# A change to a kernel

A Trainium2 kernel in Tile. Each change is traced through the code before it is run; then its result is given, and at the end why.

## The inputs

From the reference program:

~~~python
D_MODEL = 2048
BATCH = 1
SEQ = 256
DEPTH = 2
DEC_BATCH = 8
DEC_SEQ = 4
PAST_LEN = 2048
PAGE_SIZE = 128
S5_WIDTH = D_MODEL // 2
CONV_WIDTH = D_MODEL - S5_WIDTH
S5_GROUP_CH = 16
S5_GROUPS = S5_WIDTH // S5_GROUP_CH
S5_STATE = 64
IN_COLS = S5_WIDTH + 2 * CONV_WIDTH
CONV_K = 31
D_FF = (11 * D_MODEL) // 4
FFN_K = 3
PE_DIM = 256
LN_EPS = 1e-5
DT_MIN = 1e-3
DT_MAX = 1e-1
ALPHA = (2.0 * DEPTH) ** 0.25
BETA = (8.0 * DEPTH) ** -0.25
kernel_name = "hymba_s5_conformer_convffn_deepnorm_step"
~~~

The reference program's inputs, by name, type and shape:

~~~text
x_prompt: float32 [1, 256, 2048]
x_sample: float32 [8, 4, 2048]
state_s5_re: float32 [2, 8, 64, 64]
state_s5_im: float32 [2, 8, 64, 64]
cache_conv: float32 [2, 8, 30, 1024]
cache_ffn_conv: float32 [2, 8, 2, 11264]
p_prompt: float32 [2, 1, 256, 256]
p_sample: float32 [2, 8, 4, 256]
w_in: float32 [2, 2048, 3072]
s5_lam_re: float32 [2, 64, 64]
s5_lam_im: float32 [2, 64, 64]
s5_log_dt: float32 [2, 64]
s5_b_re: float32 [2, 64, 64, 16]
s5_b_im: float32 [2, 64, 64, 16]
s5_c_re: float32 [2, 64, 16, 64]
s5_c_im: float32 [2, 64, 16, 64]
s5_d: float32 [2, 64, 16]
s5_w_glu: float32 [2, 1024, 1024]
conv_w: float32 [2, 31, 1024]
conv_b: float32 [2, 1024]
conv_ln_g: float32 [2, 1024]
conv_ln_b: float32 [2, 1024]
w_out: float32 [2, 2048, 2048]
ln1_g: float32 [2, 2048]
ln1_b: float32 [2, 2048]
ffn_w_up: float32 [2, 2048, 11264]
ffn_conv_w: float32 [2, 3, 11264]
ffn_conv_b: float32 [2, 11264]
ffn_w_down: float32 [2, 5632, 2048]
ln2_g: float32 [2, 2048]
ln2_b: float32 [2, 2048]
pe_w: float32 [2, 256, 2048]
pe_w_gate: float32 [2, 2048, 2048]
ln3_g: float32 [2, 2048]
ln3_b: float32 [2, 2048]
~~~

## The kernel

This version passes the check below. Parts that the changes do not touch are left out, as marked.

~~~python
from contextlib import ExitStack
import concourse.bass as bass
import concourse.tile as tile
from concourse import mybir
from concourse.masks import make_identity
F32 = mybir.dt.float32
F32R = mybir.dt.float32r
I32 = mybir.dt.int32
AF = mybir.ActivationFunctionType
OP = mybir.AluOpType
P = 128
DM = 2048
KD = DM // P
SEQ = 256
NB = 8
NT = 4
TOK = SEQ + NB * NT
DEPTH = 2
GROUPS = 64
ST = 64
CIN = 16
NPAIR = GROUPS // 2
S5C = 8
CVC = 8
CK = 31
FF = 44
FH = (15, 15, 14)
PEK = 2
EPS = 1e-5
ALPHA = (2.0 * DEPTH) ** 0.25
CW = 30 + SEQ + 1
CS = CK - 1 + NT + 1
CBW = CW + NB * CS
STW = CBW - 3
EW = 2 + SEQ + NB * 6
TG = TOK // 3
STEP = 4
NCH = TOK // STEP
UB = 8
SB = 8
SPLIT_AHEAD = 2
# ... lines 42 to 56 stand in the diff
B_LAG = 6000.0
M0_LAG = 8000.0
L0_LAG = 4000.0
LOOK = 1
EARLY_LAG = 7000.0
EARLY_RATE = 0.5
EV_GAP = 10
NATIVE = 10
G_CUT = (32, 40, 64, 64)
U_AT = {1: [4], 2: [5], 3: [6], 4: [7]}
PRM = {}
_o = 0
for _n, _w in (("ln1_g", 16), ("ln1_b", 16), ("ln2_g", 16), ("ln2_b", 16),
               ("conv_b", 8), ("conv_ln_g", 8), ("conv_ln_b", 8), ("s5_d", 8),
               ("ffn_conv_w0", 88), ("ffn_conv_w1", 88), ("ffn_conv_w2", 88), ("ffn_conv_b", 88)):
    PRM[_n] = _o
    _o += _w
NPRM = _o
NMIX = PRM["ffn_conv_w0"]
EPARTS = ((0, 1), (2, 3, 4, 5), (6, 7), (8, 9), (10, 11, 12, 13), (14, 15))
def _order(mat, ms, ks, g):
    ms, ks = list(ms), list(ks)
    out = [(mat, k, m) for k in ks for m in ms[:g]]
    for m in ms[g:]:
        out += [(mat, k, m) for k in ks]
    return out
def layer_phases():
    ph = [("u0", _order("w_in", range(4), range(KD), 4))]
    for j in range(CVC):
        ph.append((f"p{j}", _order("w_in", [8 + j, 16 + j], range(KD), 0)))
        if j in U_AT:
            ph.append((f"v{j}", _order("w_in", U_AT[j], range(KD), 0)))
    ph.append(("g", _order("s5_w_glu", range(8), range(8), 4)))
    ph.append(("o", _order("w_out", range(KD), range(KD), 5)))
    for z, ms in enumerate(EPARTS[:3]):
        ph.append((f"e{z}", _order("pe_w", ms, range(PEK), 0)))
    j0 = 0
    for h, n in enumerate(FH):
        ms = [m for j in range(j0, j0 + n) for m in (j, FF + j)]
        ph.append((f"up{h}", _order("ffn_w_up", ms, range(KD), 5 if h == 0 else 0)))
        ks = list(range(j0, j0 + n))
        dn = [("ffn_w_down", k, m) for m in (0, 1) for k in ks[:-2]]
        dn += [("ffn_w_down", k, m) for m in (0, 1) for k in ks[-2:]]
        dn += _order("ffn_w_down", range(2, KD), ks, 0)
        ph.append((f"dn{h}", dn))
        j0 += n
    for z, ms in enumerate(EPARTS[3:]):
        ph.append((f"e{3 + z}", _order("pe_w", ms, range(PEK), 0)))
    ph.append(("pg", _order("pe_w_gate", range(KD), range(KD), 5)))
    return ph
PHASES = layer_phases()
NBLK = sum(len(b) for _, b in PHASES)
NUNIT = NBLK // UB
assert NUNIT * UB == NBLK
class Meter:
    def __init__(self, core, eng):
        self.core, self.eng = core, eng
    def __getattr__(self, name):
        f = getattr(self.eng, name)
        def call(out, *args, **kw):
# ... lines 117 to 123 stand in the diff
    def __init__(self, *t):
        self.t = t
    def __getitem__(self, ix):
        return self.t[ix[1]]
class Core:
# ... lines 129 to 137 stand in the diff
        self.lz, self.lz_n = None, 0
        self.pos = 0
        self.next_dma = 0
        self.next_hi = 0
        self.next_lo = 0
        self.raw = {}
        self.sub = {}
        self.nblk = DEPTH * NBLK
        self.early = {}
    def stream_dma(self, upto):
        upto = min(upto, self.nblk // UB - 1)
        while self.next_dma <= upto:
            u = self.next_dma
            t = self.wp.tile([P, UB * P], F32, tag="wraw", name="wraw", bufs=RAW_BUFS)
            self.nc.sync.dma_start(t, self.a["wts"][u])
            self.raw[u] = t
            self.next_dma += 1
    def stream_hi(self, upto):
        upto = min(upto, self.nblk // SB - 1)
        while self.next_hi <= upto:
            s = self.next_hi
            if s < NATIVE:
                self.stream_dma(s)
                self.sub[s] = [self.raw.pop(s)]
                self.next_hi += 1
                self.stream_dma(s + RAW_BUFS - 1)
                continue
            self.stream_dma(s + 1)
            hi = self.wp.tile([P, SB * P], F32R, tag="whi", name="whi", bufs=SUB_BUFS)
            self.nc.scalar.activation(hi, self.raw[s], AF.Copy)
            self.sub[s] = [hi]
            self.next_hi += 1
    def stream_lo(self, upto):
        upto = min(upto, self.nblk // SB - 1)
        while self.next_lo <= upto:
            s = self.next_lo
            self.stream_hi(s)
# ... lines 175 to 178 left out
            self.V.tensor_tensor(lo, self.raw.pop(s), self.sub[s][0].bitcast(F32), OP.subtract)
            self.sub[s].append(lo)
            self.next_lo += 1
            self.stream_dma(s + RAW_BUFS)
    def next_block(self):
        s, o = divmod(self.pos, SB)
        if o == 0:
            ahead = min(SPLIT_AHEAD, s)
            self.stream_hi(s + ahead + 1)
            self.stream_lo(s + ahead)
            self.sub.pop(s - 1, None)
        if o % TICK == 0:
            if s < NATIVE:
                self.need(2 * s + o // 4)
            self.tick()
        self.pos += 1
        return [w[:, o * P:(o + 1) * P] for w in self.sub[s]]
    def start(self, gen, rate):
        b = [gen, rate, 0.0]
        self.bg.append(b)
        return b
    def defer(self, n, fn):
        self.late.append([n, fn])
    def at(self, ns, fn):
        self.timed.append((self.pe_t + ns, fn))
    def run_timed(self, force=False):
        for x in list(self.timed):
            if force or x[0] <= self.pe_t:
                self.timed.remove(x)
                x[1]()
    def flush(self):
        while self.late:
            self.late.pop(0)[1]()
    def tick(self):
        for x in self.late:
            x[0] -= 1
        while self.late and self.late[0][0] <= 0:
# ... lines 216 to 225 stand in the diff
            b[2] = min(b[2] + b[1], 2 * b[1])
# ... lines 227 to 233 stand in the diff
            if b in self.bg:
                self.bg.remove(b)
            if b is self.scan:
                self.scan = None
# ... lines 238 to 244 stand in the diff
            self.step(b)
            self.run_timed(True)
    def among(self, gens):
        while gens:
            for g in list(gens):
                try:
                    x = next(g)
                except StopIteration:
                    gens.remove(g)
                    break
                if x is not None:
                    yield x
                    break
            else:
                yield None
    def pipeline(self, n, stages):
        last = max(d for d, _ in stages)
        for t in range(n + last):
            for d, f in stages:
                if 0 <= t - d < n:
                    f(t - d)
            if t >= last:
                yield
    def lazy(self, gen):
        self.lz, self.lz_n = gen, 0
    def need(self, k):
        while self.lz is not None and self.lz_n <= k + LOOK:
            try:
                next(self.lz)
                self.lz_n += 1
            except StopIteration:
                self.lz = None
    def acc_tile(self):
        while self.evq and self.evq[0][0] <= self.acc_n - 5:
            self.evict()
        self.acc_n += 1
        return self.ps.tile([P, 512], F32, tag="acc", name="acc", bufs=5)
    def evict(self):
        self.evq.pop(0)[1]()
        self.ev_pos = self.pos
    def sums(self, blocks):
        tot = {}
        for _, k, m in blocks:
            tot[m] = tot.get(m, 0) + 1
        return tot, {m: 0 for m in tot}, {}
    def run(self, blocks, xs, evac, sums=None, wide=False):
        nc = self.nc
        tot, seen, accs = sums or self.sums(blocks)
        k0, pend = blocks[0][1], []
        for _, k, m in blocks:
            if pend and k != k0:
                for out, w, xl in pend:
                    nc.tensor.matmul(out, w, xl, start=False, stop=False)
                pend = []
            w = self.next_block()
            if m not in accs:
                if wide and len(accs) == 4:
                    accs[m] = (1 << 30, self.ps.tile([P, 512], F32, tag="one", name="acc5", bufs=1))
                else:
                    t = self.acc_tile()
                    accs[m] = (self.acc_n, t)
            out = accs[m][1][:, :TOK]
            n = seen[m]
            first, last = n == 0, n == tot[m] - 1
            if len(w) == 1:
                self.pe_t += 485.0
# ... lines 311 to 317 stand in the diff
                    pend.append((out, w[0], xl))
                else:
                    nc.tensor.matmul(out, w[0], xl, start=False, stop=False)
                    nc.tensor.matmul(out, w[1], xh, start=False, stop=last)
            seen[m] += 1
            if last:
                a, t = accs.pop(m)
                self.evq.append((a, lambda m=m, t=t: evac(m, t[:, :TOK])))
            if self.evq and self.pos - self.ev_pos >= EV_GAP:
                self.evict()
        while self.evq:
            self.evict()
    def strips(self, out, w, x, start, stop):
        for b in range(4):
            c = slice(32 * b, 32 * b + 32)
            self.nc.tensor.matmul(out[c], w[:, c], x, start=start, stop=stop, tile_position=(0, 32 * b))
    def ln_begin(self, n):
        return {"n": n, "i": 0}
    def ln_tile(self, tag, bufs=1):
        return self.lp.tile([P, TOK], F32, tag=tag, name=tag, bufs=bufs)
    def ln_banks(self, st, n):
        if st["n"] != DM:
            return [self.acc_tile() for _ in range(n)]
        t = self.ps.tile([P, 2, 512], F32, tag="two", name="lnp", bufs=1)
        return [t[:, i] for i in range(n)]
    def ln_acc(self, st, v, last=False):
        nc = self.nc
        i = st["i"]
        st["i"] += 1
        if i == 0:
            def mean():
                cps = self.ln_banks(st, 1)[0]
                nc.tensor.matmul(cps[:, :TOK], self.ones_1, v, start=True, stop=True)
                st["c"], st["s1"], st["s2"] = self.ln_tile("ln_c"), self.ln_tile("ln_s1"), self.ln_tile("ln_s2")
                nc.scalar.activation(st["c"], cps[:, :TOK], AF.Copy, scale=1.0 / P)
                st["v0"] = v
# ... lines 354 to 372 left out
    def ln_pre(self, st, v, scale=1.0):
        def pre():
            st["pre"] = True
            self.V.scalar_tensor_tensor(v, v, scale, st["c"], op0=OP.mult, op1=OP.subtract)
        self.defer(3, pre)
    def ln_finish(self, st, fill=None, keep=False, subs=()):
# ... lines 379 to 402 left out
        def sub(n=1):
            while subs and n:
# ... lines 405 to 435 left out
        V.scalar_tensor_tensor(dg, self.ident[:TG, :TG].rearrange("p (o t) -> p o t", o=1).to_broadcast([TG, 3, TG]),
                               -1.0, y.rearrange("p (z o) -> p z o", o=1).to_broadcast([TG, 3, TG]),
# ... lines 438 to 441 left out
        if keep:
            for k, n in (("md", "ln_s1"), ("r", "ln_s2")):
                t = self.ln_tile(n)
                nc.scalar.activation(t, st[k], AF.Copy, scale=mul if k == "md" else 1.0)
# ... lines 446 to 453 left out
    def split_hi(self, k, src, scale=1.0):
        self.nc.scalar.activation(self.xh[k], src, AF.Copy, scale=scale)
    def split_lo(self, k, src, scale=1.0):
        if scale == 1.0:
            self.V.tensor_tensor(self.xl[k], src, self.xh[k].bitcast(F32), OP.subtract)
        else:
            self.V.scalar_tensor_tensor(self.xl[k], src, scale, self.xh[k].bitcast(F32),
                                                op0=OP.mult, op1=OP.subtract)
    def split_x(self, k, src, scale=1.0):
        self.split_hi(k, src, scale)
        self.split_lo(k, src, scale)
# ... lines 465 to 474 left out
    def ln_layer(self, st, which, fill=None):
        nc = self.nc
        early = 2 if which == 3 else 2
        self.ln_finish(st, fill, subs=[lambda m=m: self.ln_sub(st, self.x32[m]) for m in range(early)])
        gb = [(self.prm(f"ln{which}_g", m), self.prm(f"ln{which}_b", m)) for m in range(KD)]
        def norm(m):
            t = self.ln_scale(st, self.x32[m])
            g, b = gb[m]
            nc.scalar.activation(self.xh[m], t, AF.Identity, bias=b, scale=g)
            nc.scalar.activation(self.x32[m], t, AF.Identity, bias=b, scale=g)
        def low(m):
            self.V.tensor_tensor(self.xl[m], self.x32[m], self.xh[m].bitcast(F32), OP.subtract)
        self.lazy(self.pipeline(KD, ((2, norm), (3, low), (0, lambda m: m < early or self.ln_sub(st, self.x32[m])))))
# ... lines 488 to 490 left out
    def setup(self, mp):
        nc, a = self.nc, self.a
        C = DEPTH * NPAIR
        V = self.V
        room = [(self.stack_tile(mp).rearrange("p s w -> p (s w)"), 4 * STW // C)]
        room += [(self.sm[n].rearrange("p q i m -> p (q i m)"), k) for n, k in (("e", 16), ("o", 13))]
        used = [0]
        def tl(w=C):
            k = -(-w // C)
            while used[0] + k > room[0][1]:
# ... lines 501 to 529 left out
        thr = mp.tile([P, C], F32R, tag="yw", name="thr", bufs=1)
# ... lines 531 to 544 left out
        V.tensor_copy(self.fint, t1)
        sn, sh, cm, cs = tl(), tl(), tl(), tl()
        yield None
        nc.scalar.activation(sn, f, AF.Sin, scale=6.283185307179586)
        nc.scalar.activation(sh, f, AF.Sin, scale=3.141592653589793)
# ... lines 550 to 585 left out
        def cmul(o, x, y, n):
            w = [u[:, :n] for u in u1]
            y = [v.rearrange("p (k c) -> p k c", k=1).to_broadcast([P, n, C]) for v in y]
# ... lines 589 to 611 left out
        self.pe_t += 1700.0
        yield from self.wait(1500.0)
# ... lines 614 to 617 left out
    def wait(self, ns):
        t = self.pe_t + ns
        for _ in range(40):
            if self.pe_t >= t:
                return
            yield None
    def until(self, t):
        yield from self.wait(t - self.pe_t)
    def stack_tile(self, mp):
        return mp.tile([P, 4, STW], F32, tag="stack", name="stack", bufs=1)
    def s5_load(self, l, c, pool, eng, which):
        a = self.a
        if which == "b":
            bt = pool.tile([P, 4, 2, ST], F32, name="sbt", tag="sbt", bufs=1)
            eng.dma_start(bt, a["s5b"][l, c])
            return bt
        if which == "q":
            qb = pool.tile([P, 4, 2, ST], F32, name="sqb", tag="sqb", bufs=1)
            for q in range(4):
                w = self.qd[l * NPAIR + 4 * c + q].rearrange("s g w -> (s g) w")
                src = bass.AP(tensor=w.tensor, offset=w.offset, ap=[[P, 8], [0, CIN], [1, P]])
                eng.dma_start(qb[:, q].rearrange("p i s -> p (i s)"), src)
            return qb
        cc = pool.tile([P, 4, 2, CIN], F32, name="scc", tag="scc", bufs=1)
        eng.dma_start(cc, a["s5c"][l][:, 4 * c:4 * c + 4])
        bc = pool.tile([P, 4, 2, CIN], F32, name="sbc", tag="sbc", bufs=1)
        eng.dma_start(bc, a["s5bs"][l][:, 4 * c:4 * c + 4])
        return cc, bc
    def s5_into(self, m, bt, qb):
        V = self.V
        shp = [P, 4, 2, ST]
        V.tensor_tensor(m, qb, bt[:, :, 0:1].to_broadcast(shp), OP.mult)
        V.tensor_tensor(qb, qb, bt[:, :, 1:2].to_broadcast(shp), OP.mult)
# ... lines 651 to 654 left out
    def s5_out(self, l, c, cc, bc, pw, bs, work):
        nc, V = self.nc, self.V
        sl = slice(l * NPAIR + 4 * c, l * NPAIR + 4 * c + 4)
        shp = [P, 4, 4, 2 * CIN]
        m1, m2 = work(shp), work(shp)
        cb = cc.rearrange("p q i o -> p q (i o)").rearrange("p q (k w) -> p q k w", k=1).to_broadcast(shp)
        ap = [self.aP[:, i, :, sl].rearrange("p k q -> p q k").rearrange("p q (k o) -> p q k o", o=1)
              .to_broadcast(shp) for i in range(2)]
# ... lines 663 to 669 left out
        nc.scalar.activation(pw[:, :, 1, 0], cc[:, :, 1], AF.Copy, scale=-1.0)
        yield 1.0
        shp = [P, 4, 2 * CIN]
        s1, s2 = work(shp), work(shp)
        bb = bc.rearrange("p q i o -> p q (i o)")
        qq = [self.q[:, i, sl].rearrange("p (q o) -> p q o", o=1).to_broadcast(shp) for i in range(2)]
# ... lines 676 to 682 left out
    def s5_steps(self, bs, pw, kp):
        nc = self.nc
        kps = self.ps.tile([P, 512], F32, tag="one", name="kps", bufs=1)
        self.pe_t += 400.0
# ... lines 687 to 692 left out
        for g in range(2):
            nc.scalar.activation(kp[:, 3:7, g], kv, AF.Copy, scale=self.mask2[:, g:g + 1])
    def s5_early(self, l, pool):
        nc, V, eng = self.nc, self.V, self.nc.sync
        def once(n, shp):
            return pool.tile(shp, F32, name=n, tag=n, bufs=1)
        pw, bs, kp = once("pw", [P, 4, 2, 5, CIN]), once("bsm", [P, 4, 2, 2, CIN]), once("kp", [P, 7, 2, CIN])
# ... lines 700 to 703 left out
        nc.gpsimd.memset(kp[:, 0:3], 0.0)
        def work(shp):
            n = 1
            for d in shp[1:]:
                n *= d
            t = pool.tile([P, 512], F32, tag="sw", name="sw", bufs=3)[:, :n]
            if len(shp) == 3:
                return t.rearrange("p (a b) -> p a b", b=shp[2])
            return t.rearrange("p (a b c) -> p a b c", b=shp[2], c=shp[3])
        for c in range(S5C):
            bt, qb = [self.s5_load(l, c, pool, eng, w) for w in "bq"]
            cc, bc = self.s5_load(l, c, pool, eng, "o")
            yield 1.0
            yield from self.wait(EARLY_LAG)
            m = work([P, 4, 2, ST])
            yield from self.s5_into(m, bt, qb)
            ed, od, kd = [self.dp.tile(shp, F32, tag=f"{n}_d{c}", name=f"{n}_d{c}", bufs=1) for n, shp in (
                ("se", [P, 4, 2, ST]), ("so", [P, 4, 2, 4, CIN]), ("sk", [P, 7 * 2 * CIN]))]
            yield from self.wait(EARLY_LAG)
            eng.dma_start(ed, m)
            yield from self.s5_out(l, c, cc, bc, pw, bs, work)
            yield from self.wait(EARLY_LAG)
            self.s5_steps(bs, pw, kp)
            eng.dma_start(od, pw[:, :, :, 1:5])
            yield 1.0
            yield from self.wait(EARLY_LAG)
            k0 = kp[:, 3].rearrange("p g o -> p (g o)")
            V.scalar_tensor_tensor(k0, self.eye, sd[:, c:c + 1], k0, op0=OP.mult, op1=OP.add)
            yield 1.0
            yield from self.wait(EARLY_LAG)
            eng.dma_start(kd, kp.rearrange("p k g o -> p (k g o)"))
            self.early[c] = (ed, od, kd)
    def s5(self, l, mp):
        nc, a = self.nc, self.a
        V, G = self.V, nc.gpsimd
        N4 = 4 * NCH
        def once(n, shp):
            return mp.tile(shp, F32, name=n, tag=n, bufs=1)
# ... lines 742 to 748 left out
        kp = once("kp", [P, 7, 2, CIN])
# ... lines 750 to 755 left out
        def cols(c):
            return slice(l * NPAIR + 4 * c, l * NPAIR + 4 * c + 4)
        def work(shp):
            while finals:
                finals.pop(0)()
            n = 1
            for d in shp[1:]:
                n *= d
            t = mp.tile([P, 2 * N4], F32, tag="sw", name="sw", bufs=4)[:, :n]
            if len(shp) == 3:
                return t.rearrange("p (a b) -> p a b", b=shp[2])
            return t.rearrange("p (a b c) -> p a b c", b=shp[2], c=shp[3])
        def initial():
            hw = mp.tile([P, NPAIR, NB], F32, name="hw", tag="yw")
            shp = [P, NPAIR, NB]
            sl = slice(l * NPAIR, (l + 1) * NPAIR)
            ar, ai = [self.aP[:, i, 3, sl].rearrange("p (c o) -> p c o", o=1).to_broadcast(shp) for i in range(2)]
            fr, fi = fin[:, :, 0, 1:], fin[:, :, 1, 1:]
            G.tensor_tensor(fr, h0[:, :, 0], ar, OP.mult)
            G.tensor_tensor(hw, h0[:, :, 1], ai, OP.mult)
            G.tensor_tensor(fr, fr, hw, OP.subtract)
            G.tensor_tensor(fi, h0[:, :, 1], ar, OP.mult)
            G.tensor_tensor(hw, h0[:, :, 0], ai, OP.mult)
            G.tensor_tensor(fi, fi, hw, OP.add)
        def load_e(c, eng, bt=None):
            if early:
                e = mp.tile([P, 4, 2, ST], F32, name="sbt", tag="sbt", bufs=1)
                eng.dma_start(e, early[c][0])
                return (e,)
            bt = bt or self.s5_load(l, c, mp, eng, "b")
            return bt, self.s5_load(l, c, mp, eng, "q")
        def load_o(c, eng):
            if early:
                o = mp.tile([P, 4, 2, 4, CIN], F32, name="sqb", tag="sqb", bufs=1)
                eng.dma_start(o, early[c][1])
                return (o,)
            return self.s5_load(l, c, mp, eng, "o")
        def load_u(c):
            us = mp.tile([P, 4, NCH], F32, name="ust", tag="ust", bufs=2)
            d = self.u_d[c][0].rearrange("(q c) s n -> c q s n", q=4)
            for s in range(4):
                nc.sync.dma_start(us[32 * s:32 * s + 32], d[:, :, s])
            return us
        def make_e(c, bt, qb=None):
            m = bt
            if not early:
                m = work([P, 4, 2, ST])
                yield from self.s5_into(m, bt, qb)
            mf = m.rearrange("p q i s -> p (q i) s")
            ef = em.rearrange("p q i m -> p (q i) m")
            for g in range(2):
                nc.scalar.activation(ef[:, :, g * ST:(g + 1) * ST], mf, AF.Copy, scale=self.mask2[:, g:g + 1])
        def make_o(c, cc, bc=None):
            if early:
# ... lines 810 to 816 stand in the diff
                self.s5_steps(bs, pw, kp)
                self.at(PS_LAG + 500.0, lambda: state.update(k=False))
                yield None
                k0 = kp[:, 3].rearrange("p g o -> p (g o)")
                V.scalar_tensor_tensor(k0, self.eye, self.prm("s5_d", c), k0, op0=OP.mult, op1=OP.add)
                kd = self.dp.tile([P, 7 * 2 * CIN], F32, tag="k_d", name="k_d", bufs=2)
                G.dma_start(kd, kp.rearrange("p k g o -> p (k g o)"))
                pk = pw[:, :, :, 1:5]
            while state["p"] < c - 1:
                yield None
            of = om.rearrange("p q i (r g o) -> p (q i) r g o", g=2, o=CIN)
            pf = pk.rearrange("p q i k o -> p (q i) k o")
            for g in range(2):
                h = slice(g * ST, (g + 1) * ST)
                nc.scalar.activation(of[h, :, :, g], pf[h], AF.Copy)
            kw = kd.rearrange("(q c) w -> c q w", q=4)
            def back():
# ... lines 834 to 854 stand in the diff
            self.pe_t += 1000.0
            for q in range(4):
                for i in range(2):
                    self.strips(v[:, i, q * NCH:(q + 1) * NCH], em[:, q, i], us[:, q], True, True)
            return v
        def scan(c, v, tb):
            shp = [P, 2, N4]
            cosb, sinb = [tb[:, k:k + 1].to_broadcast(shp) for k in range(2)]
            A, B = work(shp), work(shp)
            V.tensor_tensor(A, v[:, :, :N4], cosb, OP.mult)
            V.tensor_tensor(B, v[:, :, :N4], sinb, OP.mult)
            yield 1.0
            V.tensor_tensor(A[:, 0], A[:, 0], B[:, 1], OP.add)
            V.tensor_tensor(A[:, 1], A[:, 1], B[:, 0], OP.subtract)
            yield 1.0
            Af = A.rearrange("p r t -> p (r t)")
            V.tensor_tensor_scan(Af, d0.rearrange("p r q n -> p (r q n)"), Af, 0.0, OP.mult, OP.add)
            yield 1.0
            V.tensor_tensor(B, A, cosb, OP.mult)
            yield 1.0
            V.tensor_tensor(A, A, sinb, OP.mult)
            yield 1.0
            Av, Bv = [t.rearrange("p r (q n) -> p r q n", n=NCH) for t in (A, B)]
            e = SEQ // STEP
            while state["p"] < c - 1:
                yield None
            for i in range(2):
                G.tensor_copy(H[:, i, :, e:], h0[:, 4 * c:4 * c + 4, i])
            V.tensor_tensor(H[:, 0, :, 1:e], Bv[:, 0, :, 0:e - 1], Av[:, 1, :, 0:e - 1], OP.subtract)
            V.tensor_tensor(H[:, 1, :, 1:e], Av[:, 0, :, 0:e - 1], Bv[:, 1, :, 0:e - 1], OP.add)
            yield 1.0
            def final():
                f = fin[:, 4 * c:4 * c + 4]
                G.tensor_tensor(f[:, :, 0, 0:1], Bv[:, 0, :, e - 1:e], Av[:, 1, :, e - 1:e], OP.subtract)
                G.tensor_tensor(f[:, :, 1, 0:1], Av[:, 0, :, e - 1:e], Bv[:, 1, :, e - 1:e], OP.add)
                for i in range(2):
                    G.tensor_tensor(f[:, :, i, 1:], f[:, :, i, 1:], Bv[:, i, :, e:], OP.add)
            finals.append(final)
        def project(c, us):
            y = self.ps.tile([P, 512], F32, tag="one", name="y", bufs=1)
            self.pe_t += 1500.0
            for q in range(4):
                o = y[:, q * NCH:(q + 1) * NCH]
                self.strips(o, tm[:, q], us[:, q], True, False)
                self.strips(o, om[:, q, 0], H[:, 0, q], False, False)
                self.strips(o, om[:, q, 1], H[:, 1, q], False, True)
            return y
        def gelu(c, y):
            y5 = mp.tile([P, N4], F32, tag="y5", name="y5", bufs=1)
            w = mp.tile([P, N4], F32, tag="yw", name="yw", bufs=1)
            nc.scalar.activation(w, y[:, :N4], AF.Square)
            nc.scalar.activation(y5, y[:, :N4], AF.Copy)
            self.at(PS_LAG + 1000.0, lambda: state.update(y=False))
            nc.scalar.activation(w, w, AF.Identity, bias=1.0, scale=0.044715)
# ... lines 909 to 915 stand in the diff
            dv = d.rearrange("(r c) q n -> c r q n", r=4)
            u = self.u32[c].rearrange("p (r n) -> p r n", r=4)
            def back():
                for q in range(4):
                    nc.sync.dma_start(u[32 * q:32 * q + 32], dv[:, :, q])
# ... lines 921 to 927 stand in the diff
                yield from self.wait(Q_LAG)
            while l and not self.u_d:
                yield None
            ge = load_e(0, nc.gpsimd, bt0)
            yield from self.wait(L0_LAG if l == 0 else LOAD_LAG)
            go = go0
            for c in range(S5C):
# ... lines 935 to 941 stand in the diff
                if c + 1 < S5C:
                    go = load_o(c + 1, nc.sync)
                    while not nxt:
# ... lines 945 to 951 stand in the diff
            G.memset(om, 0.0)
            tb = tables(0)
            initial()
# ... lines 955 to 964 stand in the diff
                streams.insert(0, tail(c, us.pop(c)))
        def loads():
            for c in range(S5C):
                while c not in self.u_d or state["p"] < c - 2:
                    yield None
                yield from self.until(self.u_d[c][1])
# ... lines 971 to 977 stand in the diff
                yield None
            state["y"] = True
            y = project(c, us)
            state["p"] = c
# ... lines 982 to 994 stand in the diff
        yield from self.among(streams)
        nc.gpsimd.dma_start(a["fin"][l], fin)
    def mixer(self, l, ph):
        nc, a = self.nc, self.a
        V = self.V
        with self.tc.tile_pool(name="mx", bufs=1) as mp:
            self.u32 = [mp.tile([P, TOK], F32, name=f"u32_{c}", tag=f"u32_{c}") for c in range(S5C)]
            cvo = [mp.tile([P, TOK], F32, name=f"cvo_{c}", tag=f"cvo_{c}") for c in range(CVC)]
            self.u_d, self.gdone = {}, []
            scan = self.scan = self.start(self.s5(l, mp), 0.0)
            def ev_u(m, acc):
                t = self.u32[m].rearrange("p (s n) -> p s n", s=STEP)
                nc.scalar.activation(t, acc.rearrange("p (n s) -> p s n", s=STEP), AF.Copy)
                d = self.dp.tile([P, STEP, NCH], F32, tag=f"u_d{m}", name=f"u_d{m}", bufs=1)
                nc.gpsimd.dma_start(d, t)
                self.u_d[m] = (d, self.pe_t + U_LAG)
            self.run(ph["u0"], self.xs, ev_u)
            cst = self.ln_begin(CVC * P)
            stacks, cbuf = {}, {}
            def stack(j):
                cb, d = cbuf.pop(j)
                cw = mp.tile([P, 4, 8, 32], F32, tag="cw", name="cw", bufs=1)
                nc.gpsimd.dma_start(cw, a["convw"][l, j])
                out = self.stack_tile(mp)
                def back(eng):
                    for s in range(4):
                        eng.dma_start(out[32 * s:32 * s + 32], d[:, s:s + STW].rearrange("(b c) w -> c b w", b=4))
                back(nc.gpsimd if j < CVC - 1 else nc.sync)
                nc.gpsimd.dma_start(a["convo"][l, j], cb)
                stacks[j] = (out, cw)
            def window(t, b, off):
                w = t[:, b, off:off + (NB - 1) * CS + NT]
                return bass.AP(tensor=w.tensor, offset=w.offset, ap=[list(w.ap[0]), [CS, NB], [1, NT]])
            gsplit = set()
            def split_g(force=False, n=S5C):
                while n and self.gdone and (force or self.gdone[0][1] <= self.pe_t):
                    c = self.gdone.pop(0)[0]
                    self.split_x(8 + c, self.u32[c])
                    gsplit.add(c)
                    n -= 1
            def conv(j):
                st, cw = stacks.pop(j)
# ... lines 1037 to 1043 stand in the diff
                        nc.tensor.matmul(o[32 * b:32 * b + 32, :SEQ], cw[:, b, k], st[:, b, 4 * k:4 * k + SEQ],
                                         start=(k == 0), stop=False, tile_position=(0, 32 * b))
                    for b in range(4):
                        nc.tensor.matmul(o[32 * b:32 * b + 32, SEQ:TOK], cw[:, b, k], window(st, b, CW + 4 * k),
                                         start=False, stop=(k == 7), tile_position=(0, 32 * b))
                nc.scalar.activation(cvo[j], o[:, :TOK], AF.Identity, bias=self.prm("conv_b", j))
                self.ln_acc(cst, cvo[j], j == CVC - 1)
            for j in range(CVC):
                cb = mp.tile([P, CBW], F32, tag="cbuf", name="cbuf", bufs=1)
                nc.gpsimd.dma_start(cb, a["convi"][l, j])
                d = self.dp.tile([P, CBW], F32, tag="cb_d", name="cb_d", bufs=2)
                cbuf[j] = (cb, d)
                part = {}
                def ev(m, acc):
                    t = mp.tile([P, TOK], F32, tag="cvt", name="cvt", bufs=3)
                    if m < 16:
                        nc.scalar.activation(t, acc, AF.Copy, scale=0.5)
                        part["v"] = t
                        return
                    nc.scalar.activation(t, acc, AF.Tanh, scale=0.5)
                    v = part["v"]
                    def glu():
                        V.scalar_tensor_tensor(cb[:, 30:30 + SEQ], t[:, :SEQ], 1.0, v[:, :SEQ],
                                               op0=OP.add, op1=OP.mult)
                        new = cb[:, CW:].rearrange("p (b t) -> p b t", t=CS)[:, :, CK - 1:CK - 1 + NT]
                        V.scalar_tensor_tensor(new, t[:, SEQ:].rearrange("p (b t) -> p b t", t=NT), 1.0,
                                               v[:, SEQ:].rearrange("p (b t) -> p b t", t=NT),
                                               op0=OP.add, op1=OP.mult)
                        nc.gpsimd.dma_start(d, cb)
                        part["done"] = True
                    self.defer(2, glu)
                self.run(ph[f"p{j}"], self.xs, ev)
                if j:
                    conv(j - 1)
                while "done" not in part:
                    self.late.pop(0)[1]()
                stack(j)
                if j in U_AT:
                    self.run(ph[f"v{j}"], self.xs, ev_u)
            def xs_g(k):
                split_g()
                while k not in gsplit:
                    self.step(scan)
# ... lines 1087 to 1089 left out
            def ev_g(m, acc):
                t = mp.tile([P, TOK], F32, tag="cvt", name="gt", bufs=3)
                nc.scalar.activation(t, acc, AF.Tanh, scale=0.25)
                w = mp.tile([P, TOK], F32, tag="cvt", name="gt", bufs=3)
# ... lines 1094 to 1099 left out
            self.finish(scan)
# ... lines 1101 to 1107 left out
            def c_norm(j):
                t = self.ln_scale(cst, cvo[j])
                nc.scalar.activation(cvo[j], t, AF.Identity, bias=self.prm("conv_ln_b", j),
                                     scale=self.prm("conv_ln_g", j))
                nc.scalar.activation(t, cvo[j], AF.Tanh, scale=0.5)
# ... lines 1113 to 1120 left out
            self.load_p(l, mp)
# ... lines 1122 to 1125 left out
            def ev_o(m, acc):
                V.scalar_tensor_tensor(self.x32[m], self.x32[m], 1.0 if m == KD - 1 else ALPHA, acc,
                                       op0=OP.mult, op1=OP.add)
                self.ln_acc(st, self.x32[m], m == KD - 1)
                if m == 6:
                    self.ln_pre(st, self.x32[KD - 1], ALPHA)
            self.run(ph["o"], xs_o, ev_o, wide=True)
        return st
    def load_p(self, l, mp):
# ... lines 1135 to 1137 left out
        p32 = mp.tile([P, PEK, TOK], F32, name="p32", tag="sw", bufs=4)
# ... lines 1139 to 1141 left out
    def embed_part(self, ph, z, e):
        self.run(ph[f"e{z}"], lambda k: (self.phi[:, k], self.plo[:, k]),
                 lambda m, acc: self.nc.scalar.activation(e[m % 8], acc, AF.Copy, scale=0.5))
    def ffn(self, l, ph, st, e8):
        nc, a = self.nc, self.a
        V = self.V
        with self.tc.tile_pool(name="ff", bufs=1) as fp:
# ... lines 1149 to 1161 left out
            def ev_up(m, acc):
# ... lines 1163 to 1172 left out
                nc.scalar.activation(o[:, :w], e[:, 2:EW], AF.Identity,
                                     bias=self.prm("ffn_conv_b", m), scale=self.prm("ffn_conv_w2", m))
# ... lines 1175 to 1185 left out
                nc.scalar.activation(th[:, :w], g[:, :w], AF.Tanh, scale=0.5)
# ... lines 1187 to 1192 left out
                nc.scalar.activation(hh[i], h, AF.Copy, scale=0.5)
# ... lines 1194 to 1196 left out
            def ev_d0(m, acc):
                V.scalar_tensor_tensor(self.x32[m], self.x32[m], ALPHA, acc, op0=OP.mult, op1=OP.add)
            def ev_dn(m, acc):
                V.tensor_tensor(self.x32[m], self.x32[m], acc, OP.add)
                if last:
                    self.ln_acc(st, self.x32[m], m == KD - 1)
                    if m == 6:
                        self.ln_pre(st, self.x32[KD - 1])
# ... lines 1205 to 1222 left out
    def embed(self, l, ph, st, e8):
        nc, a = self.nc, self.a
        V = self.V
        with self.tc.tile_pool(name="pg", bufs=1) as ep:
# ... lines 1227 to 1230 left out
            def ev(m, acc):
                t = ep.tile([P, TOK], F32, tag="et", name="et", bufs=2)
                nc.scalar.activation(t, acc, AF.Tanh, scale=0.5)
                V.scalar_tensor_tensor(t, t, 1.0, e[m], op0=OP.add, op1=OP.mult)
                V.scalar_tensor_tensor(self.x32[m], self.x32[m], 1.0 if m == KD - 1 else ALPHA, t,
                                       op0=OP.mult, op1=OP.add)
                self.ln_acc(st3, self.x32[m], m == KD - 1)
                if m == 6:
                    self.ln_pre(st3, self.x32[KD - 1], ALPHA)
# ... lines 1240 to 1243 left out
        early = 0
        self.ln_finish(st3, subs=[lambda m=m: self.ln_sub(st3, self.x32[m]) for m in range(early)])
        def out(m):
            t = self.ln_scale(st3, self.x32[m])
            nc.scalar.activation(self.x32[m], t, AF.Identity, bias=self.prm("ln3_b", m), scale=self.prm("ln3_g", m))
            nc.sync.dma_start(a["y"][m], self.x32[m])
        for _ in self.pipeline(KD, ((0, lambda m: m < early or self.ln_sub(st3, self.x32[m])), (1, out))):
            pass
    def build(self):
        nc, tc, a = self.nc, self.tc, self.a
        ctx = self.ctx
        self.pp = ctx.enter_context(tc.tile_pool(name="pp", bufs=1))
# ... lines 1256 to 1260 left out
        self.x32 = [pp.tile([P, TOK], F32, name=f"x32_{k}") for k in range(KD)]
# ... lines 1262 to 1270 left out
        for k in range(KD):
            nc.sync.dma_start(self.x32[k], a["xt"][k])
# ... lines 1273 to 1288 left out
        self.lazy(self.pipeline(KD, ((0, lambda k: self.split_hi(k, self.x32[k])),
                                     (1, lambda k: self.split_lo(k, self.x32[k])))))
# ... lines 1291 to 1294 left out
        C = DEPTH * NPAIR
# ... lines 1296 to 1298 left out
        self.fint = pp.tile([P, C], I32, name="fint")
        self.qd = self.dp.tile([C, STEP, 2, P], F32, name="q_d")
        ph = dict(PHASES)
        for l in range(DEPTH):
# ... lines 1303 to 1306 left out
            with tc.tile_pool(name="e8", bufs=1) as ep:
# ... lines 1308 to 1399 left out
def kernel(**inputs):
    import concourse.bacc as _bacc
    from concourse.bass_utils import run_bass_kernel_spmd as _run
# ... lines 1403 to 1414 left out
~~~

## The check

Each version is built for the chip and then run in the instruction-level simulator with its race detector on. The run must end, and the outputs must be finite and agree with the reference within bounds. A version can fail by a data race, a semaphore race, a deadlock, NaN or inf, wrong values, a read of memory that it has not written, or a refusal by the build. The simulator fills memory that was never written with NaN and refuses most reads of bytes that still belong to an earlier tile. Tile gives a tile its slot at its first write; tiles of one tag take their slots in the order in which the code first writes them, while other ready work may be reordered; a deadlock over slots is found when the kernel is built.

## Change 1, to the kernel above

~~~diff
--- before.py
+++ after.py
@@ -42,15 +42,15 @@
 RAW_BUFS = 4
 SUB_BUFS = 5
 LO_BUFS = 4
-RATE = (1.05, 0.9)
-SETUP_RATE = 3
-BANK = 1400.0
+BACKLOG = 1600.0
+E_LAG = 2500.0
+K_LAG = 10000.0
+D_LAG = 1000.0
 TICK = 2
 U_LAG = 8000.0
 BACK_LAG = 7000.0
 LOAD_LAG = 8000.0
 PS_LAG = 1500.0
-PJ_LAG = 6000.0
 Q_LAG = 3000.0
 W1 = 8
 MEAN = 4
@@ -117,7 +117,8 @@
             n = 1
             for d in out.shape[1:]:
                 n *= d
-            self.core.dve_t += 70.0 + n / 0.96
+            cost = 150.0 + (2.1 if name == "tensor_tensor_scan" else 1.05) * n
+            self.core.dve_c = max(self.core.dve_c, self.core.pe_t) + cost
             return f(out, *args, **kw)
         return call
 class Pair:
@@ -129,9 +130,8 @@
     def __init__(self, tc, a, ctx):
         self.tc, self.nc, self.a, self.ctx = tc, tc.nc, a, ctx
         self.V = Meter(self, tc.nc.vector)
-        self.pe_t = self.pe_l = self.dve_t = 0.0
+        self.pe_t = self.dve_c = 0.0
         self.scan = None
-        self.rate = SETUP_RATE
         self.bg = []
         self.late, self.timed = [], []
         self.evq, self.ev_pos, self.acc_n = [], 0, 0
@@ -216,10 +216,8 @@
             self.late.pop(0)[1]()
         self.run_timed()
         if self.scan:
-            self.scan[2] = min(self.scan[2] + self.rate * (self.pe_t - self.pe_l), BANK)
-            while self.scan and self.scan[2] > 0 and self.step(self.scan):
+            while self.scan and self.dve_c - self.pe_t < BACKLOG and self.step(self.scan):
                 pass
-        self.pe_l = self.pe_t
         for b in list(self.bg):
             if b is self.scan:
                 continue
@@ -227,7 +225,6 @@
             while b[2] > 0 and self.step(b):
                 pass
     def step(self, b):
-        t = self.dve_t
         try:
             cost = next(b[0])
         except StopIteration:
@@ -238,7 +235,7 @@
             return False
         if cost is None:
             return False
-        b[2] -= self.dve_t - t if b is self.scan else cost
+        b[2] -= cost
         return True
     def finish(self, b):
         while b in self.bg:
@@ -311,7 +308,7 @@
                 nc.tensor.matmul(out, w[0], self.x32[k], start=first, stop=last)
             else:
                 xh, xl = xs(k)
-                self.pe_t += 369.0
+                self.pe_t += 400.0
                 nc.tensor.matmul(out, w[0], xh, start=first, stop=False)
                 if k == k0 and not last and (pend or not seen[m]):
                     nc.tensor.matmul(out, w[1], xh, start=False, stop=False)
@@ -810,7 +807,7 @@
                 kd, pk = early[c][2], cc
             else:
                 yield from self.s5_out(l, c, cc, bc, pw, bs, work)
-                yield from self.wait(PJ_LAG)
+                yield from self.until(self.dve_c + D_LAG)
                 while state["y"]:
                     yield None
                 state["k"] = True
@@ -834,21 +831,24 @@
                 for s in range(4):
                     nc.sync.dma_start(tm[32 * s:32 * s + 32], kw[:, :, (3 - s) * 32:(3 - s) * 32 + P])
                 self.at(LOAD_LAG, lambda: state.update(o=c))
-            self.at(2000.0 if early else BACK_LAG, back)
+            self.at(2000.0 if early else K_LAG, back)
         def tables(c):
             tb = mp.tile([P, 2, N4], I32, tag="stb", name="stb", bufs=1)
             shp = [P, 4, NCH]
-            f = self.fint[:, cols(c)].rearrange("p (q o) -> p q o", o=1).to_broadcast(shp)
+            turns = self.fint[:, cols(c)].rearrange("p (q o) -> p q o", o=1).to_broadcast(shp)
             n = self.tix.rearrange("p (o n) -> p o n", o=1).to_broadcast(shp)
             tv = tb.rearrange("p k (q n) -> p k q n", n=NCH)
-            G.tensor_tensor(tv[:, 1], n, f, OP.mult)
+            G.tensor_tensor(tv[:, 1], n, turns, OP.mult)
             G.tensor_tensor(tb[:, 0], tb[:, 1], self.quart.to_broadcast([P, N4]), OP.add)
             m = self.mag[:, cols(c)].rearrange("p (q o) -> p q o", o=1).to_broadcast(shp)
             k = self.keep.rearrange("p (o n) -> p o n", o=1).to_broadcast(shp)
             for i in range(2):
                 G.tensor_tensor(d0[:, i], k, m, OP.mult)
             f = tb.bitcast(F32)
-            self.at(2500.0, lambda: nc.scalar.activation(f, tb, AF.Sin, scale=6.283185307179586 / 4294967296.0))
+            def sines():
+                nc.scalar.activation(f, tb, AF.Sin, scale=6.283185307179586 / 4294967296.0)
+                state["t"] = c
+            self.at(2500.0, sines)
             return f
         def inject(us):
             v = self.ps.tile([P, 2, 512], F32, tag="two", name="bu", bufs=1)
@@ -909,7 +909,7 @@
             yield from self.wait(1500.0)
             V.tensor_tensor(w, w, y5, OP.mult)
             nc.scalar.activation(w, w, AF.Tanh, scale=0.7978845608028654)
-            yield from self.wait(1000.0)
+            yield from self.until(self.dve_c + D_LAG)
             V.scalar_tensor_tensor(w, w, 1.0, y5, op0=OP.add, op1=OP.mult)
             d = self.dp.tile([P, 4, NCH], F32, tag="y_d", name="y_d", bufs=2)
             G.dma_start(d, w.rearrange("p (q n) -> p q n", n=NCH))
@@ -921,7 +921,7 @@
                 self.gdone.append((c, self.pe_t + LOAD_LAG))
             self.at(BACK_LAG, back)
         early = self.early
-        state = {"i": -1, "p": -1, "e": -1, "o": -1, "y": False, "k": False}
+        state = {"i": -1, "p": -1, "e": -1, "o": -1, "y": False, "k": False, "t": -1}
         finals = []
         def prep():
             if l == 0:
@@ -935,7 +935,7 @@
                 while state["i"] < c - 1:
                     yield None
                 yield from make_e(c, *ge)
-                state["e"] = c
+                self.timed.append((self.dve_c + E_LAG, lambda c=c: state.update(e=c)))
                 if c + 1 < S5C:
                     self.at(B_LAG, lambda: nxt.append(load_e(c + 1, nc.sync)))
                 yield from make_o(c, *go)
@@ -945,7 +945,6 @@
                         yield None
                     ge = nxt.pop()
                     yield from self.wait(3000.0)
-            self.rate = RATE[l]
         def main():
             if l == 0:
                 yield from self.wait(M0_LAG)
@@ -955,10 +954,11 @@
             for c in range(S5C):
                 while c not in ready or state["e"] < c:
                     yield None
-                self.rate = RATE[l]
                 v = inject(us[c])
                 state["i"] = c
                 yield from self.wait(PS_LAG)
+                while state["t"] < c:
+                    yield None
                 yield from scan(c, v, tb)
                 if c + 1 < S5C:
                     tb = tables(c + 1)
@@ -971,7 +971,7 @@
                 us[c] = load_u(c)
                 self.at(LOAD_LAG, lambda c=c: ready.add(c))
         def tail(c, us):
-            yield from self.wait(PJ_LAG)
+            yield from self.until(self.dve_c + D_LAG)
             while finals:
                 finals.pop(0)()
             while state["o"] < c or state["k"]:
@@ -982,13 +982,14 @@
             yield from self.wait(PS_LAG)
             yield from gelu(c, y)
         nxt = []
+        go0 = load_o(0, nc.gpsimd)
+        bt0 = None if early else self.s5_load(l, 0, mp, nc.gpsimd, "b")
+        if l:
+            G.tensor_copy(kp[:, 0, 0, 0:1], self.x32[0][:, 0:1])
         G.memset(bs, 0.0)
         G.memset(kp[:, 0:3], 0.0)
         G.memset(H[:, :, :, 0:1], 0.0)
-        go0 = load_o(0, nc.gpsimd)
-        bt0 = None if early else self.s5_load(l, 0, mp, nc.gpsimd, "b")
         if l == 0:
-            self.rate = SETUP_RATE
             yield from self.setup(mp)
         us, ready = {}, set()
         streams = [loads(), prep(), main()]
@@ -1037,7 +1038,7 @@
                 o = self.acc_tile()
                 for k in range(8):
                     self.tick()
-                    self.pe_t += 640.0
+                    self.pe_t += 500.0
                     if j == CVC - 2 and k >= 4:
                         split_g(n=1)
                     for b in range(4):
~~~

### Trace

1. The hunks, in order.
 - Constants: `RATE`, `SETUP_RATE`, `BANK` and `PJ_LAG` go; `BACKLOG`, `E_LAG`, `K_LAG` and `D_LAG` come.
 - `Meter`: keeps a modelled DVE finish time `dve_c`.
 - `Core.__init__`: `pe_l`, `dve_t` and `rate` go.
 - `tick` and `step`: the scan is advanced while `dve_c - pe_t < BACKLOG`.
 - `run`: modelled cost 369 becomes 400. `conv`: 640 becomes 500.
 - `make_o`: the pause before `s5_steps` (PSUM tag "one") changes; `back`, which fills `tm`, moves to `K_LAG`.
 - `tables`: `f` is split into `turns` and `f`; `sines` also sets `state["t"]`.
 - `gelu`, `tail`: pauses keyed to `dve_c`.
 - `prep`: `state["e"]` is set by a timed entry. `main`: waits on `state["t"]`.
 - Start of `s5`: first loads (tags scc/sbc/sbt, or sqb in layer 1) precede the memsets; for l=1 a Pool copy from `x32[0]` into `kp` is added.

2. Names. Are the removed names still read? The printed uses of `self.rate`, `RATE[l]`, `SETUP_RATE`, `dve_t`, `pe_l` and `PJ_LAG` all lie in the changed hunks and are gone. In `Meter`, `name` is the argument of `__getattr__`, seen by `call`; `core` is an instance attribute. `dve_c` starts at 0.0. `D_LAG`, `E_LAG` and `K_LAG` are module constants. Closed.

3. Tick loop. Can `while self.scan and ... and self.step(self.scan)` spin for ever? Every step either emits work or yields None; None returns False, and StopIteration clears `self.scan` and returns False. A yield of 1.0 with no V call does not raise `dve_c`, but each generator has a finite number of those between None yields. Closed.

4. Timed `e`. `prep` appends `(self.dve_c + E_LAG, lambda c=c: state.update(e=c))`, a tuple of the shape `run_timed` reads; `c=c` binds the value. Trip 0: make_e(0) writes `em`, the entry fires, `main` passes `state["e"] < 0`, injects and sets i=0. Trip 1: make_e(1) waits for `state["i"]` to reach 0, so it overwrites `em` only after inject(0) has been emitted. Trip 7: e=7 needs its timer, after which nothing rewrites `em`. Can e fall back? Entry c+1 is made only after i ≥ c, which itself needed e ≥ c. No.
 Does the timer fire when PE time stands still? `finish` calls `self.run_timed(True)` after each step. The loop in `xs_g` has lines left out; before the change it already needed timed `o`, `ready` and `gdone`, so the new entries join the same list.

5. The `t` guard. tables(0) registers `sines` at +2500 and `main` waits `state["t"] < 0`. If inject(0) comes sooner, `scan` is now held until the Sin has been emitted. tables(c+1) follows scan(c) and writes the same bufs=1 tag "stb" after the last reader of the old tile (`V.tensor_tensor(A, A, sinb, OP.mult)`). `sines` closes over the parameter `c` and over `f`, the bitcast of its own `tb`. `turns` feeds the multiply, so the rename leaves the values alone. Closed: the guard is strictly tighter.

6. PSUM tag "one", bufs=1. `make_o` spins on `state["y"]`, sets k=True, and `s5_steps` emits both the matmuls and the ACT evacuation of `kps` without a yield between them in the printed lines. `tail` spins on `state["k"]` and then sets y=True; y clears after `gelu` has emitted its two reads. Can both be true? The check `while state["y"]` and the set k=True have no yield between them. The pauses before them cannot change this. Closed.

7. `tm`, `om` and `kd` with `K_LAG`. back(c) is registered after `while state["p"] < c - 1`, so `tm` is rewritten after project(c-1). project(c) waits for `state["o"]` ≥ c, set inside back(c). kd(c+2) is made only after make_o(c+1) ended, hence p ≥ c, hence back(c) has run and its read of kd(c) is emitted. Trip check: kd(2) is made after project(0). The longer 10000 cannot change this.

8. Tag "sw", bufs=4. scan(c) holds A and B; `prep` stands before `main` in `streams`, so it can preempt mid-scan with m, m1, m2, s1, s2. Order A, B, m, m1, then m2 needs a slot; m's last reads, in `make_e`, are emitted before it, so m's slot can serve. Do A's later accessors depend on m2? They need `d0`, `tb`, `H` and `h0`; `H` needs project(c-1), whose `om` and `tm` come from make_o(c-1), emitted earlier. By data none depends on m2. `final` reads A and B from Pool; it is emitted by the next `work()` or by `tail(c)`, and needs no data from m2. No cycle in the printed lines. `us` has two slots: load_u(c) waits for p ≥ c-2, so it too holds.

9. Pauses. `until(self.dve_c + D_LAG)` fixes its target once, and `wait` stops after 40 yields. No infinite pause. Data order behind them is Tile's dependency tracking, not the pause.

10. Setup pace. The scan used to get 3 ns of DVE for each PE ns; now it keeps roughly level with PE. Setup borrows `stack_tile(mp)` (tag "stack", bufs=1), which stack(0) also takes after phases u0 and p0. Those are 64+32 blocks: 80 at 485 plus 16 at 400, about 45 us. A V op on a [P,64] operand now costs 150+67=217, so about 200 fit, less the splits on DVE. Does setup finish first? Its op lines are left out, so the count cannot be formed. If it runs over, the later tile waits for the release of the earlier one; a cycle could arise from setup work behind conv(0), and no printed line shows that. This remains an open risk.

11. Reordered loads. load_o(0) and the "b" load write tags scc, sbc, sbt or sqb, none of which the memsets touch. `early = self.early` is assigned above `go0 = load_o(0, nc.gpsimd)`, so the closure resolves. `setup` still follows the loads, as before, and `bs`, `kp` and `H` are still zeroed before their printed reads. For l=1 the data come from `early[c][1]`, DRAM tiles written in layer 0 under Tile's tracking.

12. The new copy `G.tensor_copy(kp[:, 0, 0, 0:1], self.x32[0][:, 0:1])`. Shapes are [P,1] on both sides, F32, both in SBUF; GpSimd may read and write SBUF, its limit being PSUM (the Trainium skill, "PSUM — Partial Sum Buffer"). `x32[0]` was written by the input load and then by layer 0. The following `G.memset(kp[:, 0:3], 0.0)` covers the copied element, so no value leaks. Both Pool instructions put a partition on the same core, so the cross-core hazard of the Trainium skill's "GPSIMD Engine Reference" does not arise for the overwrite. If the lazy norm of `x32[0]` is emitted later, it waits for this copy; the copy waits only for `kp`'s slot and earlier accesses, so there is no cycle.

13. Weighing. All other edits alter modelled time, with every reuse still behind a state flag. No certain fault was found. The riskiest new access is the Pool read of `x32[0]` into `kp`, closed by the memset behind it; the remaining doubt is the slower setup over tag "stack". The forecast is a pass.

Verdict before the run: it passes the check (chance of passing: 77 in 100).

### Result

The version passed the check. It also gave the right result on a Trainium2 chip.

## Why change 1 passed

A near version produced NaN or inf:

~~~text
NonfiniteError: stb_17788 has 226 nan elements, 0.3065321180555555%
~~~

From that version to this one:

~~~diff
--- before.py
+++ after.py
@@ -836,8 +836,8 @@
             tb = mp.tile([P, 2, N4], I32, tag="stb", name="stb", bufs=1)
             shp = [P, 4, NCH]
-            f = self.fint[:, cols(c)].rearrange("p (q o) -> p q o", o=1).to_broadcast(shp)
+            turns = self.fint[:, cols(c)].rearrange("p (q o) -> p q o", o=1).to_broadcast(shp)
             n = self.tix.rearrange("p (o n) -> p o n", o=1).to_broadcast(shp)
             tv = tb.rearrange("p k (q n) -> p k q n", n=NCH)
-            G.tensor_tensor(tv[:, 1], n, f, OP.mult)
+            G.tensor_tensor(tv[:, 1], n, turns, OP.mult)
             G.tensor_tensor(tb[:, 0], tb[:, 1], self.quart.to_broadcast([P, N4]), OP.add)
             m = self.mag[:, cols(c)].rearrange("p (q o) -> p q o", o=1).to_broadcast(shp)
@@ -846,5 +846,8 @@
                 G.tensor_tensor(d0[:, i], k, m, OP.mult)
             f = tb.bitcast(F32)
-            self.at(2500.0, lambda: nc.scalar.activation(f, tb, AF.Sin, scale=6.283185307179586 / 4294967296.0))
+            def sines():
+                nc.scalar.activation(f, tb, AF.Sin, scale=6.283185307179586 / 4294967296.0)
+                state["t"] = c
+            self.at(2500.0, sines)
             return f
         def inject(us):
@@ -919,5 +922,5 @@
             self.at(BACK_LAG, back)
         early = self.early
-        state = {"i": -1, "p": -1, "e": -1, "o": -1, "y": False, "k": False}
+        state = {"i": -1, "p": -1, "e": -1, "o": -1, "y": False, "k": False, "t": -1}
         finals = []
         def prep():
@@ -955,4 +958,6 @@
                 state["i"] = c
                 yield from self.wait(PS_LAG)
+                while state["t"] < c:
+                    yield None
                 yield from scan(c, v, tb)
                 if c + 1 < S5C:
~~~

The weakest place is the first read of the tables in `scan`. `tables` has Pool write int32 phases into `stb` and returns `f = tb.bitcast(F32)`. The Sin that turns those bits into floats is emitted only by the `self.at(2500.0, ...)` timer. Tile orders accesses as the code emits them, so a scan emitted first legally reads the integers as floats, and Sin is then ordered behind it.

In the near version nothing tied the two. After scan(c), `main` calls `tables(c + 1)`. If `ready` and `state["e"]` already allow it, `main` injects at once, which adds 1000 to `pe_t`, and waits `PS_LAG`, 1500: together no more than the 2500 of the timer. `tick` calls `run_timed` only before it steps the scan, while `inject`, `project` and `s5_steps` raise `pe_t` inside those steps, so the wait can end before the timer is looked at. `wait` also gives up after 40 yields. Integer patterns with an all-ones exponent and a nonzero mantissa are NaN. The message names `stb` itself: 226 of 128·2·288 = 73728 elements is 0.3065 %. Which trip did it is not shown.

Here `sines` sets `state["t"] = c` after emitting Sin, and `while state["t"] < c` holds the scan. The rule comes from the code, and the differing lines confirm it. The kernel before the change had no such flag; likely only its rate pacing kept Sin first (its emission order is not printed). The `turns` rename is inert, since the multiply consumed the old `f` before it was rebound.

The trace in hindsight. Step 5 decided it: it saw that the scan "is now held until the Sin has been emitted". It did not say what an early scan would read, namely raw int32 phases as floats.

Step 13 is false in "All other edits alter modelled time": the `t` guard alters emission order, and the first loads were moved. It named the Pool read of `x32[0]` as the riskiest new access; the scan's read of `tb` is not new, but the new pacing put it at more risk, as the near version's NaN shows, and the weighing passed over it.

Step 9 noted the 40-yield limit but not that `wait` can therefore end early. Its last sentence, that data order behind the pauses is Tile's and not the pause's, is false as a general rule: Tile keeps the order of emission, and without the `t` flag the pauses and timers decide whether Sin or the scan is emitted first.

The recounts hold: 64+32 = 96 blocks, 80·485 + 16·400 = 45200, 150 + 67 = 217. Step 10 rested on left-out setup lines; the pass settles its doubt about "stack", and step 8's about "sw", for this build.

To carry over. When an instruction that rewrites a tile in place is emitted from a timer, and a change alters the pacing, check that a flag set after that emission guards the first reader; Tile keeps the emitted order, even if it is the wrong one.
